# A change to a kernel

A Trainium2 kernel in raw Bass. Each change is traced through the code before it is run; then its result is given, and at the end why.

## The inputs

From the reference program:

~~~python
D_MODEL = 2048
BATCH = 1
SEQ = 256
DEPTH = 1
HEAD_DIM = 128
N_HEADS = D_MODEL // HEAD_DIM
N_FOX_HEADS = N_HEADS // 2
N_NSA_HEADS = N_HEADS - N_FOX_HEADS
NSA_GROUP = 4
NSA_KV_HEADS = N_NSA_HEADS // NSA_GROUP
D_MIX = (N_FOX_HEADS + N_NSA_HEADS) * HEAD_DIM
CMP_BLOCK = 32
CMP_STRIDE = 16
SLC_BLOCK = 64
SLC_TOPK = 16
WINDOW = 512
Q_BLOCK = 128
D_FF = -(-8 * D_MODEL // (3 * 256)) * 256
RMS_EPS = 1e-6
NEG_INF = -1e30
FORCE_SCORE = 1e9
FOX_W = N_FOX_HEADS * HEAD_DIM
NSA_W = N_NSA_HEADS * HEAD_DIM
KV_W = NSA_KV_HEADS * HEAD_DIM
IN_SPLITS = (FOX_W, FOX_W, FOX_W, N_FOX_HEADS, NSA_W, KV_W, KV_W, KV_W, KV_W, KV_W, KV_W, 3 * N_NSA_HEADS)
IN_WIDTH = sum(IN_SPLITS)
N_ATTN_HEADS = 8
ATTN_WIDTH = N_ATTN_HEADS * HEAD_DIM
N_CONV_GROUPS = 8
CONV_CH = N_CONV_GROUPS * HEAD_DIM
MIX_WIDTH = ATTN_WIDTH + CONV_CH
IN_COLS = 3 * ATTN_WIDTH + 2 * CONV_CH
CONV_K = 31
MOBA_BLOCK = 256
MOBA_TOPK = 3
Q_CHUNK = 128
N_MOD = 6
LN_EPS = 1e-5
NEG_INF_2 = -1e30
def setup_inputs(seed=0):
    out = dict(first_inputs(seed))
    for name, value in second_inputs(seed + 1).items():
        if name != "x":
            out[name + "_2"] = value
    return out
def setup_inputs(seed=0):
    import zlib
    import numpy as np
    out = dict(_drawn_inputs(seed))
    spreads = {}
    factors = {'attn_norm': 4.545,
     'fox_q_norm': 8.0,
     'fox_k_norm': 8.0,
     'nsa_q_norm': 8.0,
     'cmp_k_norm': 8.0,
     'slc_k_norm': 8.0,
     'win_k_norm': 8.0,
     'cmp_pos_k': 28.553,
     'cmp_pos_v': 7.786,
     'ffn_norm': 3.858,
     'mix_pre_g_2': 8.0,
     'mix_post_g_2': 181.127,
     'conv_b_2': 57.04,
     'conv_ln_g_2': 171.843,
     'conv_ln_b_2': 179.377,
     'ffn_pre_g_2': 182.105,
     'ffn_post_g_2': 200.0}
    for name, (base, spread) in spreads.items():
        noise = np.random.default_rng([zlib.crc32(name.encode()), seed]).standard_normal(out[name].shape)
        drawn = base * np.exp(spread * noise) if base else spread * noise
        out[name] = __import__('jax').numpy.asarray(drawn.astype(out[name].dtype))
    for name, factor in factors.items():
        out[name] = (out[name] * factor).astype(out[name].dtype)
    return out
~~~

## The kernel

This version passes the check below. Parts that the changes do not touch are left out, as marked.

~~~python
def build_two_blocks(nc, io, out):
    import concourse.bass as bass
    from concourse import mybir
    from contextlib import ExitStack
    F32, F32R = mybir.dt.float32, mybir.dt.float32r
    ACT = mybir.ActivationFunctionType
    ALU = mybir.AluOpType
    AX = mybir.AxisListType
    P = 128
    T, D = io["x"].shape[1], io["x"].shape[2]
    TT = T // P
    KD = D // P
    FF = io["w_gate"].shape[2]
    HD = io["fox_q_norm"].shape[1]
    FOX_H = io["fox_forget_bias"].shape[1]
    NSA_H, NSA_G = 8, 2
    HPG = NSA_H // NSA_G
    CW = 512
# ... lines 19 to 23 left out
    CMP_STRIDE, CMP_BLOCK = 16, io["cmp_pos_k"].shape[1]
# ... lines 25 to 27 left out
    BIG = 1e30
    TAB = T + P
# ... lines 30 to 37 left out
    def chunk(w, n0, st, prev=None, k0=0, nu=NU, n_step=0, ada=None, **more):
# ... lines 39 to 54 left out
    IN1 = [(0, ("normed", "fq", 0)), (CW, ("normed", "fq", 4)), (2 * CW, ("normed", "fk", 0)),
# ... lines 56 to 59 left out
    S_IN1 = []
# ... lines 61 to 65 left out
    SMALL_OUT = 5
# ... lines 67 to 92 left out
    def ffn(tag, dst, ada_list, f, prev=None):
# ... lines 94 to 98 left out
        for g, n in enumerate(groups):
            def pair(j, trips, prev):
# ... lines 101 to 103 left out
                elif al:
                    blocks = [al.pop(0) for _ in range(min(trips, len(al)))]
                    assert len(blocks) == trips
                    st = blocks[1][1] - blocks[0][1] if trips > 1 else 0
# ... lines 108 to 127 left out
            while j < n:
# ... lines 129 to 132 left out
                if trips > 1:
                    body, _ = pair(j, trips, nxt)
                    steps.append(dict(loop=trips, body=body))
                else:
                    body, _ = pair(j, 1, nxt)
# ... lines 138 to 216 left out
    def note(steps, last):
        for s in steps:
            for trip in range(s.get("loop", 1)):
                for c in s.get("body", [s]):
                    p = c["prev"]
                    C = c["C"] + 2 * trip
# ... lines 223 to 240 left out
    for h in range(FOX_H):
        JOBS.append(dict(q="fq", k="fk", v="fv", h=h, kv=h, o=h, chunk=h, first=True, last=True, gate=None,
                         table="mask", decay=True, cmp=False))
# ... lines 244 to 252 left out
    with top:
        def sb(name, shape, dt=F32, scope=None, side=None):
            kw = {"side": side} if side else {}
            return (scope or top).enter_context(nc.sbuf_tensor(name, shape, dt, **kw))
        def sem(name):
            return top.enter_context(nc.semaphore(name))
# ... lines 259 to 263 left out
        begin = ExitStack()
# ... lines 265 to 269 left out
        cost_mid = sb("cost_mid", [P, 2, TAB], F32, begin)
        prob_mid = sb("prob_mid", [P, 2, TAB], F32, begin)
        vcn = sb("vcn", [64, HD], F32, begin)
        pick = sb("pick", [64, NSA_G, P], F32, begin)
        filler("mid_fill", 4 * (KD * T - 2048 - 4 * TAB - 3 * P), begin)
# ... lines 275 to 280 stand in the diff
        w_hi = sb("w_hi", [P, SPLIT_SLOTS, KPU, CW], F32R)
        w_lo = sb("w_lo", [P, SPLIT_SLOTS, KPU, CW], F32R)
        ysb = sb("ysb", [P, TT, CW])
        zsb = sb("zsb", [P, TT, CW])
        ident = sb("ident", [P, P])
        ones = sb("ones", [P, P])
# ... lines 287 to 311 left out
        prob1 = sb("prob1", [P, 2, TAB], F32, right, "right")
        probT1 = sb("probT1", [P, 2, TAB], F32, right, "right")
# ... lines 314 to 316 left out
        right.close()
        right = ExitStack()
        probT2 = sb("probT2", [P, 2, TAB], F32, right, "right")
# ... lines 320 to 322 left out
        right.close()
        right = ExitStack()
        for n_ in ("act_hold_a", "act_hold_b"):
            sb(n_, [P, KD, T], F32, right, "right")
        A = ExitStack()
        heads = {n: sb(n, [P, k, T], F32, A) for n, k in
# ... lines 329 to 339 stand in the diff
        cmp_ok = sb("cmp_ok", [P, TT, 32], F32, A)
        lf = sb("lf", [P, 6, TT, FOX_H], F32, A)
        gates = sb("gates", [P, TT, 3 * NSA_H], F32, A)
        gate_e = sb("gate_e", [P, TT, 3 * NSA_H], F32, A)
        kcn = sb("kcn", [64, HD], F32, A)
        kc_ss = sb("kc_ss", [64, 3], F32, A)
        kcmpT = sb("kcmpT", [P, 64], F32, A)
        vcmp = sb("vcmp", [P, NSA_G, HD], F32, A)
        cmp_min = sb("cmp_min", [P, TT * NSA_H], F32, A)
        cmp_sum = sb("cmp_sum", [P, TT * NSA_H], F32, A)
        row_min1 = sb("row_min1", [P, 2, TT], F32, A)
        row_sum1 = sb("row_sum1", [P, 2, TT], F32, A)
        row_inv1 = sb("row_inv1", [P, 2, TT], F32, A)
        A.close()
        B = ExitStack()
# ... lines 355 to 357 left out
        mask2 = sb("mask2", [P, T], F32, B)
# ... lines 359 to 376 left out
        bank = [top.enter_context(nc.psum_tensor(f"bank{i}", [P, CW], F32)) for i in range(8)]
# ... lines 378 to 380 left out
        MISC = [bank[6], bank[7]]
# ... lines 382 to 390 left out
        cols_turned, cols_ready = sem("cols_turned"), sem("cols_ready")
# ... lines 392 to 398 left out
        ws_split_hi, ws_split, small_mm, small_out = (sem("ws_split_hi"), sem("ws_split"), sem("small_mm"),
                                                      sem("small_out"))
        head_sq, head_std_ready = sem("head_sq"), sem("head_std_ready")
        turned, turn_out_a, turn_out_d = sem("turned"), sem("turn_out_a"), sem("turn_out_d")
# ... lines 403 to 406 left out
        ada_bias_loaded, ada_used, ada_summed, ada_out = (sem("ada_bias_loaded"), sem("ada_used"),
                                                          sem("ada_summed"), sem("ada_out"))
        gate_loaded = sem("gate_loaded")
        blk_zero, blk_ready, cmp_used = sem("blk_zero"), sem("blk_ready"), sem("cmp_used")
# ... lines 411 to 417 stand in the diff
        scored, reduced, exped, scaled, p_turned, p_out, pv_done = (
            sem("scored"), sem("reduced"), sem("exped"), sem("scaled"), sem("p_turned"), sem("p_out"),
            sem("pv_done"))
        o_hi, o_lo = sem("o_hi"), sem("o_lo")
# ... lines 422 to 429 left out
        chain_d, chain_a, chain_p = sem("chain_d"), sem("chain_a"), sem("chain_p")
        READ_SEM = {"gate": sig_ready, "up": h_ready, "glu": glu_sig, ("free", 0): acc_free[0],
                    ("free", 1): acc_free[1]}
        def wait_read(eng, C, r=None):
            key, value = READ[C]
            eng.wait_ge(READ_SEM[key], at(value, r, 2))
# ... lines 436 to 447 left out
        def keep(eng, prev, t, put, done):
# ... lines 449 to 456 left out
            elif kind == "plain" and prev[1] == "kcvc":
                put(heads["kc"][:, :, cols_t], v(0, 2), 1.0)
                put(heads["vc"][:, :, cols_t], v(2, 4), 1.0).then_inc(done, 1)
            elif kind == "plain":
# ... lines 461 to 468 left out
            first = sum(1 for g in CONV_POOL if g < 4)
            return n + 1 + (first if PRODUCTS[n][1] < 4 else len(CONV_POOL))
        def cost_of(j):
# ... lines 472 to 479 stand in the diff
                    with eng.Fori(0, s["loop"]) as r:
                        for c in s["body"]:
                            do(c, r)
# ... lines 483 to 485 left out
        def _(sp):
# ... lines 487 to 493 left out
            params = [(rows0[r0:r0 + k, :], src) for src, r0, k in ROWS0[1:]]
# ... lines 495 to 549 left out
            c0 = S_OUT1[0]
# ... lines 551 to 555 left out
            def load_out1(c, r):
                if c is c0:
                    sp.wait_ge(scored, FOX_H)
# ... lines 559 to 567 left out
                    sp.dma_start(gate_row1[:, :], io["mix_post_g_2"][0].partition_broadcast(P)).then_inc(
# ... lines 569 to 577 left out
            sp.dma_start(gate_row2[:, :], io["ffn_post_g_2"][0].partition_broadcast(P)).then_inc(gate_loaded, 16)
# ... lines 579 to 583 left out
            for n, (c0, c1) in enumerate(((0, 1024), (1024, 1536), (1536, D))):
                sp.wait_ge(x_out, 3 + n)
                sp.dma_start(out[0, P:T, c0:c1], x_res[:, 1, c0:c1]).then_inc(out_stored, 16)
            sp.wait_ge(out_stored, 16 * 5)
        @block.gpsimd
        def _(pool):
            n = [0]
            def link(ins):
                n[0] += 1
                ins.then_inc(chain_p, 1)
                pool.wait_ge(chain_p, n[0])
            link(pool.memset(ident[:, :], 0.0))
            pool.affine_select(out=ident[:, :], in_=ident[:, :], pattern=[[-1, P]], compare_op=ALU.not_equal,
                               fill=1.0, base=0, channel_multiplier=1).then_inc(ident_made, 1)
            for i, val in enumerate((1e-6, 1e-5, 1.0, 0.0)):
                link(pool.memset(consts[:, i:i + 1], val))
            link(pool.memset(ones[:, :], 1.0))
            pool.memset(norm_shift[:, 0:2, :], 0.0).then_inc(tables_made, 1)
# ... lines 602 to 610 stand in the diff
            dist = alibi[:, NSA_H - 1, :]
            link(pool.iota(dist, pattern=[[-1, T]], base=P, channel_multiplier=1,
                           allow_small_or_imprecise_dtypes=True))
            for h in range(NSA_H):
                slope = 2.0 ** (-8.0 * (h + 1) / NSA_H)
                link(pool.tensor_scalar(alibi[:, h, :], dist, slope, None, ALU.mult))
                link(pool.tensor_tensor(alibi[:, h, :], alibi[:, h, :], mask[:, :], ALU.add))
            pat = [[P, TT], [0, NSA_H], [-CMP_STRIDE, 32]]
            base = -(CMP_BLOCK - 1)
            link(pool.iota(cmp_tab[:, :, :, :], pattern=pat, base=base, channel_multiplier=1,
                           allow_small_or_imprecise_dtypes=True))
            for h in range(NSA_H):
                slope = 2.0 ** (-8.0 * (h + 1) / NSA_H)
                link(pool.tensor_scalar(cmp_tab[:, :, h, :], cmp_tab[:, :, h, :], slope, None, ALU.mult))
            link(pool.affine_select(out=cmp_tab[:, :, :, :], in_=cmp_tab[:, :, :, :], pattern=pat,
                                    compare_op=ALU.is_ge, fill=BIG, base=base, channel_multiplier=1))
            link(pool.memset(cmp_ok[:, :, :], 1.0))
            link(pool.affine_select(out=cmp_ok[:, :, :], in_=cmp_ok[:, :, :], pattern=[pat[0], pat[2]],
                                    compare_op=ALU.is_ge, fill=0.0, base=base, channel_multiplier=1))
# ... lines 630 to 643 stand in the diff
                                    fill=BIG, base=P, channel_multiplier=1))
            pool.memset(uT[:, :, 0:CONV_K - 1], 0.0).then_inc(uT_zero, 1)
            pool.wait_ge(uT_zero, 1)
            pool_at = {}
            done = 0
            for half in range(2):
                pool.wait_ge(turn_out_a, TURNS.index(("glu", half)) + 1)
                pool.wait_ge(turn_out_d, TURNS.index(("glu", half)) + 1)
                for g in [g for g in CONV_POOL if g // 4 == half]:
                    pool.tensor_scalar(convT[:, g, :], uT[:, g, 0:T], conv_w_cols[:, g, 0:1], cols[:, 86 + g:87 + g],
                                       ALU.mult, ALU.add).then_inc(conv_pool, 1)
                    done += 1
                    pool_at[g] = done
                for n, (k, g) in enumerate(PRODUCTS):
                    if g // 4 == half:
                        pool.wait_ge(conv_prod, n + 1)
                        pool.wait_ge(conv_pool, pool_at[g])
                        pool.tensor_tensor(convT[:, g, :], convT[:, g, :], conv_tmp[:, n % N_TMP, :],
                                           ALU.add).then_inc(conv_pool, 1)
# ... lines 663 to 665 left out
        def _(pe):
            pe.wait_ge(ident_made, 1)
            pe.wait_ge(gain_loaded, 16)
            pe.transpose(MISC[0][:, 0:KD], rows0[0:KD, :], ident[0:KD, 0:KD]).then_inc(gain_turned, 1)
            def turn_params():
# ... lines 671 to 677 left out
                ins.then_inc(cols_turned, 1)
# ... lines 679 to 693 left out
            def early_gemm(c):
                turn_x(0)
                turn_x(1)
                def after(u):
                    if u + 2 < NU:
                        turn_x(u + 2)
                gemm(c, None, lambda u: pe.wait_ge(act_lo_done, u + 1), after)
            def in1_gemm(c, r):
                if c is S_IN1[1]:
# ... lines 703 to 708 stand in the diff
                    gemm(c, r)
            def out1_gemm(c, r):
                if c is S_OUT1[3]:
                    gemm(c, r, after=lambda u: turn_x(NU + u) if u < 6 else None)
                else:
                    gemm(c, r)
# ... lines 715 to 724 left out
            def first_gemm(c, n):
# ... lines 726 to 732 left out
                pe.matmul(MISC[1][:, 0:T], ones[:, :], ysb[:, 1, 0:T], start=True, stop=True).then_inc(rs_spread, 1)
                def after(u):
                    if u + 2 < NU:
                        turn_raw(n, u + 2)
                gemm(c, None, lambda u: pe.wait_ge(act_hi_done, n * NU + u + 1), after)
            def small_gemm(u):
                if u == 0:
                    pe.wait_ge(ws_split, 1)
                    pe.wait_ge(cols_ready, 2)
                for kk in range(KPU):
                    k = KPU * u + kk
                    st = ws[:, k, :, :].rearrange("p s n -> p (s n)")
                    pe.matmul(MISC[0][0:2 * N_SMALL, 0:T], st, act_hi[:, k, :], start=(k == 0), stop=False)
                    ins = pe.matmul(MISC[0][0:2 * N_SMALL, 0:T], st, act_lo[:, k, :], start=False,
# ... lines 747 to 752 stand in the diff
                    for part in range(2):
                        ins = pe.matmul(MISC[0][:, t * N_SMALL:(t + 1) * N_SMALL],
                                        ysb[0:2 * N_SMALL, 0, t * P:(t + 1) * P],
                                        ident[0:2 * N_SMALL, part * N_SMALL:(part + 1) * N_SMALL],
                                        start=(part == 0), stop=(part == 1))
                ins.then_inc(small_mm, 1)
            def consume(prev, C, r):
                if prev is None or prev[0] in ("value", "keep_a", "add", "gate"):
                    return
                if prev[0] == "up":
# ... lines 763 to 766 left out
                    for t in range(TT):
                        for c in range(HPC):
                            ins = pe.transpose(TURN[t][:, c * P:(c + 1) * P], zsb[:, t, c * P:(c + 1) * P], ident[:, :])
# ... lines 770 to 783 left out
                ins.then_inc(turned, 1)
# ... lines 785 to 812 left out
            def gemm(c, r, before=lambda u: None, after=lambda u: None, units=None):
                C, nu = c["C"], c["nu"]
                by_tile = {TAIL["C"]: SPLIT_SLOTS}.get(C, 1) if C in BY_TILE else 0
                for u in units or range(nu):
                    if u == 0:
                        if c is S_OUT1[0] or c is S_OUT2[0]:
                            pe.wait_ge(reduced, 2 * (N_JOB1 if c is S_OUT1[0] else len(JOBS)))
                        if C >= 2:
                            wait_read(pe, C - 2, r)
                    if c.get("first") == "mix1":
                        pe.wait_ge(o_lo, KPU * (u + 1))
                    if c.get("first") == "mix2" and u < NU - CONV_G // KPU:
                        pe.wait_ge(o_lo, N_OUT_1 + KPU * (u + 1))
                    if c.get("first") == "mix2" and u >= NU - CONV_G // KPU:
                        pe.wait_ge(ln_lo, 1 if u < NU - CONV_G // KPU // 2 else 2)
                    if c.get("first") == "ffn":
                        pe.wait_ge(mid_lo_done, 2 * (c["pairs"] - (0 if u >= nu - 2 else 1)))
                    before(u)
                    if u < nu - by_tile:
                        products(c, r, u, range(TT)).then_inc(parts_used, 1)
                    elif u == nu - by_tile:
                        for uu in range(u, nu):
                            ins = products(c, None, uu, [0])
                        ins.then_inc(half_done, 1)
                        for uu in range(u, nu):
                            products(c, None, uu, [1]).then_inc(parts_used, 1)
                    after(u)
                    if u == min(4, nu - 4):
                        consume(c["prev"], C, r)
                    if c is S_IN1[SMALL_OUT] and u == 6:
                        small_fold()
                    a = c["ada"]
                    if a and a["half"] == 1 and u == 5:
                        pe.wait_ge(ada_used, at(2 * (a["A"] + 4), r, 16))
                        if a["blk"] >= 1:
                            pe.wait_ge(ada_out, at(a["blk"], r, 1))
                        if a["kind"] == "col":
                            for j in range(4):
                                ins = pe.matmul(MISC[0][:, j:j + 1], ada_acc[:, j * P:(j + 1) * P], ones[:, 0:1],
                                                start=True, stop=True)
                        else:
                            ins = pe.matmul(MISC[0][:, :], ones[:, :], ada_acc[:, :], start=True, stop=True)
                        ins.then_inc(ada_summed, 1)
            def scores(j, j0):
                b, s = JOBS[j], bank[2 + j % 2]
                if j - j0 >= 2:
                    pe.wait_ge(reduced, 2 * (j - 1))
# ... lines 860 to 874 stand in the diff
                n = len(IN1) - 2 if j0 == 0 else len(TURNS)
                wait_read(pe, C - 2)
                pe.wait_ge(turn_out_a, n)
                pe.wait_ge(turn_out_d, n)
                for j in (j0, j0 + 1):
                    scores(j, j0)
            def attend(j0, j1, probT, hook=lambda i: None):
# ... lines 882 to 889 left out
                def values(j):
# ... lines 891 to 899 left out
                    if b["cmp"]:
                        pe.wait_ge(vc_ready, 1)
                        pe.wait_ge(cmp_pT_out, 1)
                        r0 = 32 * (b["h"] % 4)
                        ins = pe.matmul(o[:, 0:T], vcmp[r0:r0 + 32, b["kv"], :],
                                        cmp_probT[r0:r0 + 32, b["h"] // 4, :], start=False, stop=True)
# ... lines 906 to 912 left out
                        values(i - 3)
                    hook(i)
            early_gemm(S_IN1[0])
            run(S_IN1[1:], pe, in1_gemm)
# ... lines 917 to 922 stand in the diff
                    pe.wait_ge(raw_loaded[R % RAW_SLOTS], 16 * (R // RAW_SLOTS + 1))
                    w = raw[:, R % RAW_SLOTS].rearrange("p a n -> p (a n)")
                    for l in range(8):
                        ins = pe.matmul(MISC[kind][0:64, 0:HD], blk[:, 8 * j + l, :], w[:, l * HD:(l + 1) * HD],
                                        start=(j + l == 0), stop=(j == 3 and l == 7))
                    ins.then_inc(cmp_used, 1)
            def compressed(i):
                if i == 2:
                    compress(1, (0, 1))
                    pe.wait_ge(kc_n, 1)
                    pe.transpose(MISC[0][:, T:T + 64], kcn[:, :], ident[0:64, 0:64]).then_inc(kc_turned, 1)
# ... lines 934 to 942 left out
                if i in (5, 6):
                    pe.wait_ge(kc_ready, 1)
                    for h in range(4 * (i - 5), 4 * (i - 4)):
                        for t in range(TT):
                            g = h // HPG
                            c0 = (t * NSA_H + h) * 32
# ... lines 949 to 966 left out
            gemm(S_FFN1[0], None, lambda u: pe.wait_ge(act_lo_done, NU + u + 1),
# ... lines 968 to 996 left out
        def _(act):
            chain = [0]
            def link(ins):
                chain[0] += 1
                ins.then_inc(chain_a, 1)
                act.wait_ge(chain_a, chain[0])
# ... lines 1003 to 1012 left out
            def last_square(prev, C, t):
                _, dst, q, how, i = prev
# ... lines 1015 to 1052 left out
            def in1_split(c, r):
# ... lines 1054 to 1056 left out
                def after(u):
# ... lines 1058 to 1076 left out
            def ffn1_split(c):
                def after(u):
# ... lines 1079 to 1086 left out
            def pre(prev, C, r):
# ... lines 1088 to 1091 left out
                if kind == "gate":
# ... lines 1093 to 1095 left out
                    for t in range(TT):
                        g = rstd[:, 1, t:t + 1] if q < FF // CW else 1.0
                        act.activation(ysb[:, t, :], A_[t][:, :], ACT.Silu, scale=g).then_inc(sig_ready, 1)
                elif kind == "add" and prev[4] is not None:
                    _, dst, n, how, i = prev
# ... lines 1101 to 1120 left out
                elif kind == "glu":
                    for t in range(TT):
                        act.activation(zsb[:, t, :], A_[t][:, :], ACT.Sigmoid).then_inc(glu_sig, 1)
                elif kind == "plain":
                    i = TURNS.index(prev)
                    if i >= 1:
                        act.wait_ge(turned, i)
# ... lines 1128 to 1147 left out
            def post(prev, C, r):
# ... lines 1149 to 1160 left out
                act.wait_ge(turned, i + 1)
# ... lines 1162 to 1171 left out
            def split(c, r, before=lambda u: None, units=None, after=lambda u: None):
                prods = list(c.get("products", []))
                for u in units or range(c["nu"]):
# ... lines 1175 to 1189 left out
                    if c is S_IN1[SMALL_OUT + 1] and u == 6:
                        act.wait_ge(lf_d, 1)
                        link(act.activation(lf[:, 2], lf[:, 1], ACT.Exp, scale=-1.0))
                        act.activation(lf[:, 3], lf[:, 2], ACT.Ln, bias=consts[:, 2:3]).then_inc(lf_a, 1)
                        act.activation(gate_e[:, :, :], small[:, :, FOX_H:], ACT.Exp, scale=-1.0).then_inc(gate_exp, 1)
# ... lines 1195 to 1199 left out
            def attend(j0, j1, probT, row_min, row_sum, hook=lambda i: None):
                for i in range(j0, j1 + 3):
# ... lines 1202 to 1209 left out
                    if j0 + 2 <= i < j1 + 2:
# ... lines 1211 to 1214 left out
                        act.activation(probT[:, j % 2, :], bank[j % 2][:, 0:TAB], ACT.Copy).then_inc(p_out, 1)
# ... lines 1216 to 1300 left out
        def _(dve):
            chain = [0]
            def link(ins):
                chain[0] += 1
                ins.then_inc(chain_d, 1)
                dve.wait_ge(chain_d, chain[0])
            def mean_root(i):
                n = 2 if i == 4 else D // CW
                dve.wait_ge(ss_act, SQ_AT[i, 0 if i == 0 else TT - 1, n - 1])
                dve.tensor_reduce(mean_sq[:, i, :], sq_sum[:, i, :, 0:n], AX.X, ALU.add).then_inc(ms_ready, 1)
# ... lines 1311 to 1363 left out
            def gather(u):
# ... lines 1365 to 1372 left out
                dve.tensor_tensor(blk[:, 16 * j:16 * j + 16, 32 * g:32 * g + N_CMP], tok,
                                  pc.unsqueeze(2).to_broadcast([P, 16, N_CMP]), ALU.add).then_inc(blk_ready, 1)
            def in1_split(c, r):
# ... lines 1376 to 1378 left out
                def after(u):
# ... lines 1380 to 1387 left out
                    if c is S_IN1[1] and u == 6:
                        dve.wait_ge(cols_turned, 1)
                        dve.tensor_copy(cols[:, 0:110], MISC[0][:, 0:110]).then_inc(cols_ready, 1)
# ... lines 1391 to 1399 left out
                    if c is S_IN1[2] and u == 2:
                        for g in range(NSA_G):
                            dve.tensor_copy(pick[:, g, :].rearrange("p (q n) -> p q n", n=32),
                                            ident[0:64, 32 * g:32 * g + 32].unsqueeze(1).to_broadcast([64, 4, 32])).then_inc(
# ... lines 1404 to 1406 left out
                    if c is S_IN1[2] and u == 4:
                        dve.wait_ge(ws_split_hi, 1)
                        dve.tensor_tensor(ws[:, :, 1, :], w_small[:, :, :], ws[:, :, 0, :].bitcast(F32),
                                          ALU.subtract).then_inc(ws_split, 1)
# ... lines 1411 to 1413 left out
            def ffn1_split(c):
                def after(u):
# ... lines 1416 to 1422 left out
            def pre(prev, C, r):
# ... lines 1424 to 1440 left out
                if kind == "add":
                    _, dst, n, how, i = prev
# ... lines 1443 to 1455 left out
                    if how == "gated_sum":
                        for t in range(TT):
                            dve.wait_ge(ss_act, SQ_AT[i, t, n])
                            o = d[:, t, cols_n]
                            dve.tensor_tensor(o, o, gate_row2[:, cols_n], ALU.mult).then_inc(y_gated, 1)
                    return
                if kind in ("normed", "kv"):
# ... lines 1463 to 1470 left out
                    if i >= 1:
                        dve.wait_ge(turned, i)
# ... lines 1473 to 1479 left out
                elif kind == "glu":
                    i = TURNS.index(prev)
                    dve.wait_ge(turned, i)
                    for t in range(TT):
                        dve.wait_ge(glu_sig, 2 * prev[1] + t + 1)
                        dve.tensor_tensor(ysb[:, t, :], zsb[:, t, :], a_keep[:, t, :], ALU.mult).then_inc(glu_ready, 1)
            def post(prev, C, r):
                if prev is None or prev[0] in ("value", "keep_a", "add", "gate"):
                    return
                if prev[0] == "up":
                    q = prev[1]
                    k0 = at(prev[2], r, 4)
                    for t in range(TT):
                        dve.wait_ge(mid_hi_done, at(2 * q + t + 1, r, 2))
                        dve.tensor_tensor(mid_lo[:, bass.ds(k0, 4), t * P:(t + 1) * P],
                                          TURN[t][:, :].rearrange("p (k t) -> p k t", t=P),
                                          mid_hi[:, bass.ds(k0, 4), t * P:(t + 1) * P].bitcast(F32),
                                          ALU.subtract).then_inc(mid_lo_done, 1)
                    return
                dve.wait_ge(turned, TURNS.index(prev) + 1)
# ... lines 1500 to 1535 left out
            def ada_keep(a, r):
                dve.wait_ge(ada_summed, at(a["blk"] + 1, r, 1))
                if a["kind"] == "col":
                    j0 = a["dst"]
                    dve.tensor_copy(mod_cols[:, bass.ds(at(j0, r, 4), 4)], MISC[0][:, 0:4]).then_inc(ada_out, 1)
                else:
                    row = gate_row1 if a["kind"] == "row" else gate_row2
                    o = row[:, bass.ds(at(a["dst"], r, CW), CW)]
                    dve.tensor_tensor(o, MISC[0][:, :], o, ALU.mult).then_inc(ada_out, 1)
            def split(c, r, before=lambda u: None, after=lambda u: None, units=None):
                nu = c["nu"]
                conv = list(c.get("conv", []))
                for u in units or range(nu):
# ... lines 1549 to 1553 left out
                    dve.tensor_tensor(w_lo[:, U % SPLIT_SLOTS].rearrange("p k n -> p (k n)"),
                                      raw[:, R % RAW_SLOTS].rearrange("p k n -> p (k n)"),
                                      w_hi[:, U % SPLIT_SLOTS].bitcast(F32).rearrange("p k n -> p (k n)"),
                                      ALU.subtract).then_inc(lo_done, 1)
# ... lines 1558 to 1571 left out
                    if c is S_IN1[SMALL_OUT + 1] and u == 3:
                        dve.wait_ge(small_mm, 2)
                        dve.tensor_tensor(small[:, :, :], MISC[0][:, 0:TT * N_SMALL].rearrange("p (t n) -> p t n", t=TT),
                                          rstd[:, 0, :].unsqueeze(2).to_broadcast([P, TT, N_SMALL]),
                                          ALU.mult).then_inc(small_out, 1)
                    if u == 3:
                        pre(c["prev"], c["C"], r)
                    if c is S_IN1[SMALL_OUT] and u == 3:
                        dve.wait_ge(small_mm, 1)
                        dve.tensor_copy(ysb[0:2 * N_SMALL, 0, 0:T], MISC[0][0:2 * N_SMALL, 0:T]).then_inc(
                            small_folded, 1)
                    if c is S_IN1[SMALL_OUT + 1] and u == 3:
                        dve.wait_ge(small_out, 1)
                        link(dve.tensor_tensor(lf[:, 0], small[:, :, 0:FOX_H],
# ... lines 1586 to 1594 stand in the diff
                if u < nu - 1:
                    return
                if c["ada"] and nu < 7 and c is not S_FFN1[-1]:
                    ada_step(c, r, 3)
                post(c["prev"], c["C"], r)
            def early_split(c, i, j1):
                if j1 - 2 <= i < j1 - 2 + EARLY:
                    split(c, None, units=[i - (j1 - 2)])
            def attend(j0, j1, row_min, row_sum, row_inv, hook=lambda i: None):
# ... lines 1604 to 1617 stand in the diff
                        b = JOBS[j]
                        dve.wait_ge(exped, 2 * j + 2)
                        link(dve.reciprocal(row_inv[:, j % 2, :], row_sum[:, j % 2, :]))
                        if b["gate"] is not None:
                            link(dve.tensor_tensor(row_inv[:, j % 2, :], row_inv[:, j % 2, :],
                                                   gates[:, :, b["gate"]], ALU.mult))
                        for t, c0, n in ((0, 0, P), (1, P, T)):
                            dve.tensor_scalar(prob_of(j)[:, c0:c0 + n], prob_of(j)[:, c0:c0 + n],
                                              row_inv[:, j % 2, t:t + 1], None, ALU.mult).then_inc(scaled, 1)
                    if i >= j0 + 4 and JOBS[i - 4]["last"]:
                        b = JOBS[i - 4]
                        dve.wait_ge(o_hi, b["o"] + 1)
                        dve.tensor_tensor(mid_lo[:, b["chunk"], :], bank[4 + b["o"] % 2][:, 0:T],
                                          mid_hi[:, b["chunk"], :].bitcast(F32), ALU.subtract).then_inc(o_lo, 1)
                    hook(i)
            def last_add(prev, C, t):
                _, dst, q, how, i = prev
# ... lines 1635 to 1656 left out
            def gated_add():
                for t in range(TT):
                    for h in range(2):
                        cols_h = slice(h * D // 2, (h + 1) * D // 2)
                        dve.scalar_tensor_tensor(x_res[:, t, cols_h], y_acc[:, t, cols_h], rstd[:, 3, t:t + 1],
                                                 x_res[:, t, cols_h], ALU.mult, ALU.add).then_inc(x_new, 1)
                dve.wait_ge(x_new, 2 * TT)
            def gated_out(t, c0, c1):
                dve.scalar_tensor_tensor(x_res[:, t, c0:c1], y_acc[:, t, c0:c1], rstd[:, 5, t:t + 1],
                                         x_res[:, t, c0:c1], ALU.mult, ALU.add).then_inc(x_out, 1)
            dve.wait_ge(gain_turned, 1)
            dve.tensor_copy(norm_scale[:, 0, :], MISC[0][:, 0:KD]).then_inc(gain_ready, 1)
# ... lines 1669 to 1672 left out
            def compressed(i):
                early_split(S_OUT1[0], i, N_JOB1)
                if i == 2:
                    dve.wait_ge(kc_std, 1)
                    link(dve.reciprocal(kc_ss[:, 2:3], kc_ss[:, 1:2]))
                    dve.tensor_scalar(kcn[:, :], MISC[0][0:64, 0:HD], kc_ss[:, 2:3], None, ALU.mult).then_inc(kc_n, 1)
                if i == 3:
                    dve.wait_ge(kc_turned, 1)
                    dve.tensor_scalar(kcmpT[:, :], MISC[0][:, T:T + 64], cols[:, 83:84], None, ALU.mult).then_inc(
                        kc_ready, 1)
                    dve.wait_ge(cmp_used, 8)
                    dve.tensor_copy(vcn[:, :], MISC[1][0:64, 0:HD]).then_inc(vc_n, 1)
                if i == 5:
                    dve.wait_ge(vc_spread, 1)
                    dve.tensor_copy(vcmp[:, :, :], MISC[0][:, 0:NSA_G * HD].rearrange("p (g d) -> p g d", d=HD)).then_inc(
# ... lines 1688 to 1692 left out
                if i == 7:
                    link(dve.tensor_reduce(cmp_min[:, :], cmp_cost[:, :, :], AX.X, ALU.min))
                    dve.tensor_tensor(cmp_cost[:, :, :], cmp_cost[:, :, :],
                                      cmp_min[:, :].unsqueeze(2).to_broadcast([P, TT * NSA_H, 32]),
                                      ALU.subtract).then_inc(cmp_shift, 1)
# ... lines 1698 to 1703 left out
                if i == 9:
# ... lines 1705 to 1709 left out
                    dve.tensor_tensor(cmp_prob[:, :, :], cmp_prob[:, :, :],
                                      cmp_min[:, :].unsqueeze(2).to_broadcast([P, TT * NSA_H, 32]),
                                      ALU.mult).then_inc(cmp_p, 1)
# ... lines 1713 to 1732 left out
            def layer_norm(i):
                if i == N_JOB1 + 2:
                    dve.wait_ge(ln_sum, 1)
                    link(dve.tensor_scalar(conv_mu[:, :], MISC[0][:, 0:T], 1.0 / CONV_CH, None, ALU.mult))
                    dve.tensor_tensor(convT[:, :, :], convT[:, :, :],
                                      conv_mu[:, :].unsqueeze(1).to_broadcast([P, CONV_G, T]),
                                      ALU.subtract).then_inc(ln_d, 1)
# ... lines 1740 to 1743 left out
                if i == len(JOBS) + 1:
                    dve.wait_ge(ln_d, 2)
                    for half in range(2):
                        part = convT[:, half * CONV_G // 2:(half + 1) * CONV_G // 2, :]
                        dve.tensor_tensor(part, part, conv_rs[:, :].unsqueeze(1).to_broadcast([P, CONV_G // 2, T]),
                                          ALU.mult).then_inc(ln_y, 1)
            def conv_lo(half):
                k0, k1 = half * CONV_G // 2, (half + 1) * CONV_G // 2
                dve.wait_ge(ln_hi, half + 1)
                dve.tensor_tensor(mid_lo[:, CONV_G + k0:CONV_G + k1, :], convT[:, k0:k1, :],
                                  mid_hi[:, CONV_G + k0:CONV_G + k1, :].bitcast(F32), ALU.subtract).then_inc(
# ... lines 1755 to 1774 left out
            for t in range(TT):
                last_add(LAST_FFN2, LAST_C["ffn2"], t)
                dve.wait_ge(ss_act, SQ_AT[5, t, 3])
                dve.tensor_tensor(y_acc[:, t, q3], y_acc[:, t, q3], gate_row2[:, q3], ALU.mult).then_inc(y_gated, 1)
                dve.tensor_reduce(mean_sq[:, 5, t:t + 1], sq_sum[:, 5, t, :], AX.X, ALU.add).then_inc(ms_end, 1)
# ... lines 1780 to 1795 left out
def kernel(**inputs):
# ... lines 1797 to 1802 left out
    for name in INPUTS:
        a = np.ascontiguousarray(inputs[name])
        arrays[f"in_{name}"] = a
        io[name] = nc.dram_tensor(f"in_{name}", a.shape, mybir.dt.from_np(a.dtype), kind="ExternalInput").ap()
# ... lines 1807 to 1811 left out
~~~

## The check

Each version is built for the chip and then run in the instruction-level simulator with its race detector on. The run must end, and the outputs must be finite and agree with the reference within bounds. A version can fail by a data race, a semaphore race, a deadlock, NaN or inf, wrong values, a read of memory that it has not written, or a refusal by the build. The simulator fills memory that was never written with NaN and refuses most reads of bytes that still belong to an earlier tile.

## Change 1, to the kernel above

~~~diff
--- before.py
+++ after.py
@@ -275,6 +275,10 @@
         blk_k = sb("blk_k", [P, CMP_BLOCK, 64], F32, begin)
         blk_v = sb("blk_v", [P, CMP_BLOCK, 64], F32, begin)
         begin.close()
+        decays = ExitStack()
+        N_TABS = 5
+        tabs = sb("tabs", [P, N_TABS, TAB], F32, decays)
+        decays.close()
         mid_hi = sb("mid_hi", [P, KD, T], F32R)
         mid_lo = sb("mid_lo", [P, KD, T], F32R)
         raw = sb("raw", [P, RAW_SLOTS, KPU, CW])
@@ -329,11 +333,14 @@
                  (("fq", FOX_H), ("fk", FOX_H), ("nq", NSA_H), ("kc", NSA_G), ("vc", NSA_G), ("ks", NSA_G),
                   ("kw", NSA_G))}
         vals = {n: sb(n, [P, TT, k, HD], F32, A) for n, k in (("fv", FOX_H), ("vs", NSA_G), ("vw", NSA_G))}
+        A1 = ExitStack()
+        spread = sb("spread", [P, TT, 2, 4, 32], F32, A1)
+        cumT = sb("cumT", [P, 2, T], F32, A1)
+        A1.close()
         ws = sb("ws", [P, KD, 2, N_SMALL], F32R, A)
         small = sb("small", [P, TT, N_SMALL], F32, A)
         forget_bias = sb("forget_bias", [P, FOX_H], F32, A)
         upper = sb("upper", [P, P], F32, A)
-        after_key = sb("after_key", [P, T], F32, A)
         mask = sb("mask", [P, T], F32, A)
         alibi = sb("alibi", [P, NSA_H, T], F32, A)
         cmp_tab = sb("cmp_tab", [P, TT, NSA_H, 32], F32, A)
@@ -411,7 +418,8 @@
         kc_std, kc_n, kc_turned, kc_ready, vc_n, vc_spread, vc_ready, pick_made = (
             sem("kc_std"), sem("kc_n"), sem("kc_turned"), sem("kc_ready"), sem("vc_n"), sem("vc_spread"),
             sem("vc_ready"), sem("pick_made"))
-        lf_a, lf_d, span_ready = sem("lf_a"), sem("lf_d"), sem("span_ready")
+        lf_a, lf_d, spread_zero, spread_made = sem("lf_a"), sem("lf_d"), sem("spread_zero"), sem("spread_made")
+        cum_summed, cum_copied, decay_made = sem("cum_summed"), sem("cum_copied"), sem("decay_made")
         gate_exp, gates_ready = sem("gate_exp"), sem("gates_ready")
         cmp_scored, cmp_shift, cmp_exp, cmp_p, cmp_pT, cmp_pT_out = (
             sem("cmp_scored"), sem("cmp_shift"), sem("cmp_exp"), sem("cmp_p"), sem("cmp_pT"), sem("cmp_pT_out"))
@@ -472,8 +480,11 @@
             return (cost1 if FOX_H <= j < N_JOB1 else cost_mid)[:, j % 2, :]
         def prob_of(j):
             return (prob1 if FOX_H <= j < N_JOB1 else prob_mid)[:, j % 2, :]
-        def span_of(j):
-            return ysb[:, j % 2, 0:T].rearrange("p (t q) -> p t q", q=P)
+        def decay_of(h):
+            if h < N_TABS:
+                return tabs[:, h, :]
+            two = ysb[:, :, :].rearrange("p a b -> p (a b)")
+            return two[:, (h - N_TABS) * TAB:(h - N_TABS + 1) * TAB] if h < N_TABS + 2 else zsb[:, 0, 0:TAB]
         def run(steps, eng, do):
             for s in steps:
                 if "loop" in s:
@@ -602,9 +613,6 @@
             link(pool.memset(upper[:, :], 1.0))
             link(pool.affine_select(out=upper[:, :], in_=upper[:, :], pattern=[[1, P]], compare_op=ALU.is_ge,
                                     fill=0.0, base=0, channel_multiplier=-1))
-            link(pool.memset(after_key[:, :], 1.0))
-            link(pool.affine_select(out=after_key[:, P:T], in_=after_key[:, P:T], pattern=[[-1, P]],
-                                    compare_op=ALU.is_ge, fill=0.0, base=-1, channel_multiplier=1))
             link(pool.memset(mask[:, :], 0.0))
             link(pool.affine_select(out=mask[:, :], in_=mask[:, :], pattern=[[-1, T]], compare_op=ALU.is_ge,
                                     fill=BIG, base=P, channel_multiplier=1))
@@ -630,14 +638,20 @@
             pool.memset(blk_k[:, :, :].rearrange("p l (g n) -> p l g n", g=NSA_G)[:, :, :, N_CMP:], 0.0).then_inc(blk_zero, 1)
             pool.memset(blk_v[:, :, :].rearrange("p l (g n) -> p l g n", g=NSA_G)[:, :, :, N_CMP:], 0.0).then_inc(blk_zero, 1)
             pool.memset(ada_bias[:, :], 0.0).then_inc(tables_made, 1)
-            pool.wait_ge(lf_d, 2)
-            pool.wait_ge(turned, len([c for _, c in IN1 if c[0] != "value"]))
-            for j in range(FOX_H):
-                if j >= 2:
-                    pool.wait_ge(scored, j - 1)
-                pool.tensor_scalar(span_of(j)[:, 0, :], upper[:, :], lf[:, 5, 0, j:j + 1], None, ALU.mult)
-                pool.tensor_scalar(span_of(j)[:, 1, :], upper[:, :], lf[:, 5, 1, j:j + 1], None,
-                                   ALU.mult).then_inc(span_ready, 1)
+            pool.wait_ge(small_mm, 1)
+            pool.memset(spread[:, :, :, :, :], 0.0).then_inc(spread_zero, 1)
+            pool.wait_ge(cum_copied, 1)
+            pool.wait_ge(cols_turned, 1)
+            pool.wait_ge(ws_split, 1)
+            for h in range(FOX_H):
+                if h == N_TABS:
+                    pool.wait_ge(turned, len([c for _, c in IN1 if c[0] != "value"]))
+                tab, r0 = decay_of(h), 32 * (h % 4)
+                if h >= 1:
+                    pool.wait_ge(decay_made, h)
+                link(pool.partition_broadcast(tab[:, P:TAB], cumT[r0:r0 + 1, h // 4, :]))
+                link(pool.tensor_tensor(tab[:, 0:P], mask[:, P:T], tab[:, P:2 * P], ALU.subtract))
+                pool.tensor_tensor(tab[:, P:TAB], mask[:, :], tab[:, P:TAB], ALU.subtract).then_inc(decay_made, 1)
             pool.wait_ge(o_lo, N_OUT_1)
             link(pool.memset(mask2[:, :], 0.0))
             link(pool.affine_select(out=mask2[:, :], in_=mask2[:, :], pattern=[[-1, T]], compare_op=ALU.is_ge,
@@ -703,6 +717,8 @@
                     gemm(c, r, after=lambda u: turn_params() if u == 2 else None)
                 elif c is S_IN1[3]:
                     gemm(c, r, after=small_gemm)
+                elif c is S_IN1[SMALL_OUT + 2]:
+                    gemm(c, r, after=lambda u: cum_gemm() if u == 6 else None)
                 elif c is S_IN1[-1]:
                     gemm(c, r, after=lambda u: first_scores(0) if u == NU - 2 else None)
                 else:
@@ -747,6 +763,16 @@
                                     stop=(k == KD - 1))
                 if u == NU - 1:
                     ins.then_inc(small_mm, 1)
+            def cum_gemm():
+                pe.wait_ge(spread_made, 1)
+                pe.wait_ge(small_out, 1)
+                for g in range(2):
+                    st = [spread[:, t, g, :, :].rearrange("p a m -> p (a m)") for t in range(TT)]
+                    o = MISC[0][:, g * T:(g + 1) * T]
+                    pe.matmul(o[:, 0:P], st[0], upper[:, :], start=True, stop=True)
+                    pe.matmul(o[:, P:T], st[0], ones[:, :], start=True, stop=False)
+                    ins = pe.matmul(o[:, P:T], st[1], upper[:, :], start=False, stop=True)
+                ins.then_inc(cum_summed, 1)
             def small_fold():
                 pe.wait_ge(small_folded, 1)
                 for t in range(TT):
@@ -860,15 +886,7 @@
                 q, k = heads[b["q"]], heads[b["k"]]
                 for t, c0, n in ((0, 0, P), (1, P, T)):
                     ins = pe.matmul(s[:, c0:c0 + n], q[:, b["h"], t * P:(t + 1) * P], k[:, b["kv"], 0:n],
-                                    start=True, stop=not b["decay"])
-                    if b["decay"]:
-                        h = b["h"]
-                        pe.wait_ge(span_ready, j + 1)
-                        if t == 1:
-                            pe.matmul(s[:, c0:c0 + P], lf[:, 5, 0, h:h + 1].to_broadcast([P, P]),
-                                      after_key[:, P:T], start=False, stop=False)
-                        ins = pe.matmul(s[:, c0:c0 + n], span_of(j)[:, t, :], after_key[:, T - n:T], start=False,
-                                        stop=True)
+                                    start=True, stop=True)
                 ins.then_inc(scored, 1)
             def first_scores(j0):
                 C = (C_IN1 if j0 == 0 else LAST_C["in2"])
@@ -917,6 +935,7 @@
             def compress(kind, pieces):
                 blk = (blk_k, blk_v)[kind]
                 pe.wait_ge(blk_zero, kind + 1)
+                pe.wait_ge(cum_copied, 1)
                 pe.wait_ge(blk_ready, 4 * (kind + 1))
                 for j in pieces:
                     R = R_CMP + 4 * kind + j
@@ -1586,9 +1605,17 @@
                                                forget_bias[:, :].unsqueeze(1).to_broadcast([P, TT, FOX_H]), ALU.add))
                         dve.scalar_tensor_tensor(lf[:, 1], lf[:, 0], -1.0, lf[:, 0], ALU.mult, ALU.max).then_inc(lf_d, 1)
                         link(dve.tensor_scalar(lf[:, 4], lf[:, 0], 0.0, None, ALU.min))
+                    if c is S_IN1[SMALL_OUT + 3] and u == 1:
+                        dve.wait_ge(cum_summed, 1)
+                        dve.tensor_copy(cumT[:, :, :].rearrange("p g t -> p (g t)"), MISC[0][:, :]).then_inc(
+                            cum_copied, 1)
                     if c is S_IN1[SMALL_OUT + 2] and u == 1:
                         dve.wait_ge(lf_a, 1)
                         dve.tensor_tensor(lf[:, 5], lf[:, 3], lf[:, 4], ALU.subtract).then_inc(lf_d, 1)
+                        dve.wait_ge(lf_d, 2)
+                        dve.wait_ge(spread_zero, 1)
+                        dve.tensor_copy(spread[:, :, :, :, 0], lf[:, 5].rearrange("p t (g a) -> p t g a", a=4)).then_inc(
+                            spread_made, 1)
                         dve.wait_ge(gate_exp, 1)
                         link(dve.tensor_scalar(gate_e[:, :, :], gate_e[:, :, :], 1.0, None, ALU.add))
                         dve.reciprocal(gates[:, :, :], gate_e[:, :, :]).then_inc(gates_ready, 1)
@@ -1604,14 +1631,17 @@
                 for i in range(j0, j1 + 4):
                     if i < j1:
                         b = JOBS[i]
-                        tab = {"mask": lambda: mask[:, :], "mask2": lambda: mask2[:, :],
-                               "alibi": lambda: alibi[:, b["h"], :]}[b["table"]]()
+                        tab = {"mask2": lambda: mask2[:, :], "alibi": lambda: alibi[:, b["h"], :],
+                               "mask": lambda: None}[b["table"]]()
+                        if b["decay"]:
+                            dve.wait_ge(decay_made, b["h"] + 1)
                         dve.wait_ge(scored, i + 1)
                         if i - j0 >= 2:
                             dve.wait_ge(exped, 2 * (i - 1))
                         for t, c0, n in ((0, 0, P), (1, P, T)):
                             dve.tensor_tensor_reduce(cost_of(i)[:, c0:c0 + n], bank[2 + i % 2][:, c0:c0 + n],
-                                                     tab[:, T - n:T], 1.0, 3.0e38, ALU.add, ALU.min,
+                                                     decay_of(b["h"])[:, c0:c0 + n] if b["decay"] else tab[:, T - n:T],
+                                                     1.0, 3.0e38, ALU.add, ALU.min,
                                                      row_min[:, i % 2, t:t + 1]).then_inc(reduced, 1)
                     if j0 < i <= j1:
                         j = i - 1
~~~

### Trace

1. The hunks, in order.
 - `tabs` [P, 5, TAB] in a scope closed just before `mid_hi`.
 - `spread` and `cumT` in scope `A1`, closed just before `ws`; `after_key` is gone.
 - `span_ready` is replaced by `spread_zero`, `spread_made`, `cum_summed`, `cum_copied` and `decay_made`.
 - `span_of` becomes `decay_of` (`tabs`, `ysb`, `zsb`).
 - Pool drops `after_key` and the spans, and gains a memset and eight table builds.
 - PE gains `cum_gemm` in `S_IN1[7]`, loses the decay matmuls, and `compress` waits on `cum_copied`.
 - DVE writes `spread`, copies `cumT`, and adds the decay table in the reduce.

2. Is `tabs` safe over `mid_hi`? TAB = 384, so it takes 1920 floats. The filler formula `KD * T - 2048 - 4 * TAB - 3 * P` puts 2048 floats in front of `cost_mid`, if the left-out begin tensors are those 2048. `tabs` ends at 1920, below `cost_mid` and `prob_mid`, which are live during attention. The early tensors there have their reads ordered by `cols_turned` and `ws_split` as far as the names show (`rows0`, `w_small`). Lines 265 to 269 are left out, so the rest cannot be listed.

3. Do outputs overwrite a table too soon? Fox job h writes `mid_hi[:, h, :]`, floats 256h to 256h+255. Job 0 hits table 0, job 1 hits floats 256 to 511 (tables 0 and 1), and job 4 hits 1024 to 1279 (tables 2 and 3). No table index exceeds the job's own. Output h follows `reduced` for h through `exped`, `scaled`, `p_turned` and `pv_done`. The DVE reduces that read tables up to h are therefore complete. This closes.

4. Does `A1` collide with `ws`? `spread` is 2·2·4·32 = 512 floats and `cumT` is 2·256 = 512, together 1024. `ws` is 16·2·32 = 1024 floats with N_SMALL = 8 + 24. The memset waits `small_mm` ≥ 1, attached to the last matmul that reads `ws` at u = NU - 1. PE had waited `ws_split`, which itself follows `ws_split_hi`, so the writers are covered too. `cumT` is written after `cum_summed`, later still. The overlay is ordered.

5. Who writes `spread` before PE reads it? Pool zeroes all 512 floats and increments `spread_zero`. DVE in chunk 7, u = 1, writes `lf[:, 5]`, waits `lf_d` ≥ 2 and `spread_zero`, then copies into column 0 of each 32. Both sides have shape [P, 2, 2, 4]. The explicit `lf_d` wait is needed, since the Trainium skill's Vector engine page says the drain does not make a same-engine read-after-write safe. PE waits `spread_made`.

6. Does the `cum_gemm` arithmetic hold? `upper[k, q]` is 1 for q ≥ k, so the first matmul gives the inclusive sum for the first 128 tokens. For the second 128, `st[0]` against `ones` gives the whole first tile, and `st[1]` against `upper` is added with `start=False`. Output partition 32a of half g holds head 4g + a, which matches `r0 = 32 * (h % 4)` and `h // 4`.

7. Can the repeated starts in one bank destroy a sum? The Trainium skill's PSUM page says `first_mm` clears bits over the bank, not data. Order for g = 0: columns 0..127 complete, 128..255 start, 128..255 add while their bits are set. Then g = 1 clears bits, but no later matmul adds into g = 0. All four groups keep their values, and 2·256 columns fill exactly one bank.

8. Is `MISC[0]` free? The prior small result is read by DVE in chunk 6, and `cum_gemm` waits `small_out`. The copy to `cumT` occurs in chunk 8, u = 1. `compress` waits `cum_copied` before writing `MISC[0]`. Whether any ada work uses this bank in chunks 7 or 8 depends on left-out lines; the small path already keeps the bank across chunks 3 to 6.

9. Can these waits form a cycle? DVE at chunk 7, u = 1 needs ACT's logarithm from chunk 6, u = 6, and Pool's memset after chunk 3. PE at chunk 7, u = 6 needs that DVE copy. DVE at chunk 8, u = 1 waits for PE's chunk 7, u = 6, whose split weights DVE issued before. Input chunks number 11 by the widths, so indices 7 and 8 exist and are distinct from the last. No cycle shows.

10. Pool loop, trip h = 0: it waits `cum_copied`, broadcasts 256 values to `tab[:, 128:384]`, links, writes `tab[:, 0:128] = mask[:, 128:256] - cum[0:128]`, links, then subtracts in place. The links wait for completion, which the Trainium skill's GPSIMD page requires between instructions where another core's partitions are read. Trip 4 uses floats 1536 to 1919. Trip 5 waits for all turns, then uses `ysb` 0..383; trip 6 uses 384..767 of 1024; trip 7 uses `zsb` 0..383. `decay_made` ends at 8 and DVE waits h + 1.

11. Is the broadcast itself legal from partitions 32, 64 and 96? The source is one SBUF row at a quadrant start and the engine is GpSimd, which can do cross-partition movement. The Trainium skill does not state a start-partition rule for this operation. It remains a risk, not a finding.

12. Are `ysb` and `zsb` idle in attention? The old span used `ysb` after the same `turned` count. `zsb` is new here. Printed uses are the sigmoid, product and up-turn phases, outside the block 1 fox jobs. The ACT attention lines are left out, so scratch use of `zsb` cannot be excluded or asserted.

13. Is the mathematics unchanged? The old matmuls added cum[q] − cum[key]. The new table adds mask − cum[key]. The missing cum[q] is constant along a row, and the minimum is subtracted from that same row before the exponential, so probabilities agree. For t = 0, `mask[:, 128:256]` permits key ≤ p; for t = 1, the whole mask permits key ≤ 128 + p. The slices `[c0:c0+n]` match these. Accumulated fp32 magnitudes leave rounding small, and BIG stays finite.

14. What went with the removed PE block? The `span_ready` wait guarded only span operands. The score matmul now has `start=True, stop=True`. Bank reuse still waits `reduced`. `tab` is `None` only for table "mask"; printed jobs with it have `decay=True`, and a non-decay job using it would need a left-out line.

15. No fault is established. The riskiest access is Pool's reuse of the `mid_hi` bytes for `tabs`, closed by `ws_split`, `cols_turned` and the 256h against 384h bound. The residual risks are the broadcast's source partition and hidden uses of `zsb`. The forecast is that the version passes.

Verdict before the run: it passes the check (chance of passing: 72 in 100).

### Result

The version passed the check. It also gave the right result on a Trainium2 chip.

## Why change 1 passed

A near version failed with a data race:

~~~text
RaceCondition: Serialization hazard (Pool instruction with Q7 core 2 reading SBUF partitions 32-47 then Pool instruction with Q7 core 0 reading SBUF partitions 32-47): the earlier instruction is Pool instruction #55 and engine Pool is only synchronized with Pool instructions through #54 when the current instruction issues; two Q7 cores both reading, or both writing, the same 16 SBUF partitions at the same time can corrupt data and hang the Pool engine (seen on trn2 hardware). Make the Pool engine wait for the earlier instruction's completion before it issues the current one.
Earlier instruction:
[cut]
~~~

From that version to this one:

~~~diff
--- before.py
+++ after.py
@@ -648,4 +648,6 @@
                     pool.wait_ge(turned, len([c for _, c in IN1 if c[0] != "value"]))
                 tab, r0 = decay_of(h), 32 * (h % 4)
+                if h >= 1:
+                    pool.wait_ge(decay_made, h)
                 link(pool.partition_broadcast(tab[:, P:TAB], cumT[r0:r0 + 1, h // 4, :]))
                 link(pool.tensor_tensor(tab[:, 0:P], mask[:, P:T], tab[:, P:2 * P], ALU.subtract))
~~~

The easiest place to break was the seam between two trips of the Pool loop. Trip h ends in a `pool.tensor_tensor(...).then_inc(decay_made, 1)` that is not wrapped in `link`. Trip h + 1 opens with `pool.partition_broadcast(...)` from `cumT[r0:r0 + 1, ...]`.

At h = 1, `r0` is 32. The subtract of trip 0 starts at partition 0, so its Q7 core 2 reads partitions 32-47. The broadcast's operand starts at 32, so its core 0 reads those same partitions. The near version's message states this pair (core 2, then core 0, both on 32-47) and says Pool was synchronized only through #54. The part of it shown does not name the two code lines, so likely #55 is the unlinked subtract of trip 0, since every printed Pool instruction before it in the trip is linked.

`if h >= 1: pool.wait_ge(decay_made, h)` makes Pool wait for that subtract. Only these subtracts increment `decay_made`, one per trip, so the value h means trips 0 to h - 1 are done. Different cores also meet at h = 2, 3, 5, 6 and 7, where `r0` is 64, 96, 32, 64 and 96. At h = 4 `r0` is 0 and core 0 meets itself. The deciding rule comes from the message: two cores must not both read, or both write, the same 16 partitions at once. This version also gave the right result on a chip.

The trace in hindsight. The forecast was right, but the trace did not close the main risk. Step 10 traced the Pool loop and its links, yet never took up the unlinked last subtract or the wait on `decay_made` at the next trip's start. It applied the rule for a core reading what another wrote, not the read-against-read rule of the message.

Step 14 is false: "guarded only span operands". The removed matmuls also read `after_key` and `lf[:, 5]` behind that wait; this is harmless, as those reads went too.

Step 15 names `tabs` over `mid_hi` as riskiest; the near run points to the loop seam. The chip result settles step 11's doubt about broadcasts from 32, 64 and 96. Steps 2, 8 and 12 rested partly on left-out lines.

To carry over. When a Pool loop adds an instruction whose operand starts at a nonzero partition beside full-height Pool instructions, map cores to partitions from each start and check for a completion wait between every neighbouring pair, including last of one trip to first of the next, even where both only read.
